# A change to a kernel

A Trainium2 kernel in Tile for eight cores. Each change is traced through the code before it is run; then its result is given, and at the end why.

## The inputs

From the reference program:

~~~python
D_MODEL = 2048
BATCH = 1
SEQ = 256
DEPTH = 2
MIX_WIDTH = D_MODEL
MLSTM_WIDTH = MIX_WIDTH // 2
MLSTM_HEADS = 4
MLSTM_DV = MLSTM_WIDTH // MLSTM_HEADS
MLSTM_DK = MLSTM_DV // 2
MLSTM_CHUNK = 64
POOL_WIDTH = MIX_WIDTH - MLSTM_WIDTH
POOL_WINDOWS = (2, 4, 8, 16)
POOL_GROUP = POOL_WIDTH // len(POOL_WINDOWS)
EVEN_SIZES = (MLSTM_HEADS * MLSTM_DK, MLSTM_HEADS * MLSTM_DK, MLSTM_WIDTH, MLSTM_WIDTH, MLSTM_HEADS, MLSTM_HEADS, POOL_WIDTH)
EVEN_IN = sum(EVEN_SIZES)
GLA_HEADS = 4
GLA_DK_TOTAL = D_MODEL // 2
GLA_DV_TOTAL = D_MODEL
GLA_DK = GLA_DK_TOTAL // GLA_HEADS
GLA_DV = GLA_DV_TOTAL // GLA_HEADS
GLA_GATE_RANK = 16
GLA_TAU = 16.0
GLA_CHUNK = 32
ODD_SIZES = (GLA_DK_TOTAL, GLA_DK_TOTAL, GLA_DV_TOTAL, GLA_DV_TOTAL, GLA_GATE_RANK)
ODD_IN = sum(ODD_SIZES)
PEER_KEYS = 128
PEER_EXPERTS = PEER_KEYS * PEER_KEYS
PEER_HEADS = 8
PEER_QDIM = 256
PEER_HALF = PEER_QDIM // 2
PEER_TOPK = 16
PEER_BLOCK = 128
N_EVEN = (DEPTH + 1) // 2
N_ODD = DEPTH // 2
def setup_float32(seed: int = 0) -> dict:
    key = jax.random.key(0)
    ks = jax.random.split(key, 21)
    f32 = jnp.float32
    def nrm(k, shape, std):
        return jax.random.normal(k, shape, f32) * std
    def gain(k, shape):
        return 1.0 + 0.02 * jax.random.normal(k, shape, f32)
    return {
        'x': jax.random.normal(ks[0], (BATCH, SEQ, D_MODEL), f32),
        'e_norm': gain(ks[1], (N_EVEN, D_MODEL)),
        'e_w_in': nrm(ks[2], (N_EVEN, D_MODEL, EVEN_IN), D_MODEL ** -0.5),
        'e_b_igate': nrm(ks[3], (N_EVEN, MLSTM_HEADS), 0.1),
        'e_b_fgate': 3.0 + nrm(ks[4], (N_EVEN, MLSTM_HEADS), 0.5),
        'e_head_gain': gain(ks[5], (N_EVEN, MLSTM_WIDTH)),
        'e_w_pool': nrm(ks[6], (N_EVEN, len(POOL_WINDOWS), POOL_GROUP, POOL_GROUP), POOL_GROUP ** -0.5),
        'e_pool_scale': gain(ks[7], (N_EVEN, POOL_WIDTH)),
        'e_w_out': nrm(ks[8], (N_EVEN, MIX_WIDTH, D_MODEL), MIX_WIDTH ** -0.5),
        'o_norm': gain(ks[9], (N_ODD, D_MODEL)),
        'o_w_in': nrm(ks[10], (N_ODD, D_MODEL, ODD_IN), D_MODEL ** -0.5),
        'o_w_gate': nrm(ks[11], (N_ODD, GLA_GATE_RANK, GLA_DK_TOTAL), GLA_GATE_RANK ** -0.5),
        'o_b_gate': nrm(ks[12], (N_ODD, GLA_DK_TOTAL), 0.1),
        'o_head_gain': gain(ks[13], (N_ODD, GLA_DV_TOTAL)),
        'o_w_out': nrm(ks[14], (N_ODD, GLA_DV_TOTAL, D_MODEL), GLA_DV_TOTAL ** -0.5),
        'f_norm': gain(ks[15], (DEPTH, D_MODEL)),
        'f_w_q': nrm(ks[16], (DEPTH, D_MODEL, PEER_HEADS * PEER_QDIM), D_MODEL ** -0.5),
        'f_sub_keys': nrm(ks[17], (DEPTH, PEER_HEADS, 2, PEER_KEYS, PEER_HALF), PEER_HALF ** -0.5),
        'f_u': nrm(ks[18], (DEPTH, PEER_EXPERTS, D_MODEL), D_MODEL ** -0.5),
        'f_v': nrm(ks[19], (DEPTH, PEER_EXPERTS, D_MODEL), PEER_HEADS ** -0.5),
        'final_norm': gain(ks[20], (D_MODEL,)),
    }
def setup_float32(seed=0):
    import zlib
    import numpy as np
    out = dict(_drawn_inputs(seed))
    spreads = {}
    factors = {'e_b_igate': 200.0, 'o_head_gain': 28.488, 'final_norm': 23.652}
    for name, (base, spread) in spreads.items():
        noise = np.random.default_rng([zlib.crc32(name.encode()), seed]).standard_normal(out[name].shape)
        drawn = base * np.exp(spread * noise) if base else spread * noise
        out[name] = jnp.asarray(drawn.astype(out[name].dtype))
    for name, factor in factors.items():
        out[name] = (out[name] * factor).astype(out[name].dtype)
    return out
def setup_inputs():
    return {k: jnp.asarray(v).astype(jnp.bfloat16) for k, v in setup_float32(0).items()}
~~~

## The kernel

This version passes the check below. Parts that the changes do not touch are left out, as marked.

~~~python
import numpy as np
import ml_dtypes
from contextlib import ExitStack
import concourse.bass as bass
import concourse.tile as tile
from concourse import mybir
from concourse.kernels.custom_comms.mesh import (
    tile_mesh_allgather_device,
    tile_mesh_alltoall_device,
)
F32 = mybir.dt.float32
BF = mybir.dt.bfloat16
HF = mybir.dt.float16
I32 = mybir.dt.int32
U8 = mybir.dt.uint8
ALU = mybir.AluOpType
AF = mybir.ActivationFunctionType
AX = mybir.AxisListType
RG = [list(range(8))]
EPS = 1e-6
CA, CB, HB = "core_a", "core_b", "hbm"
ALL = (CA, CB, HB)
HD = (CA, CB)
# ... lines 24 to 43 left out
def bc(ap, axis, n):
    a = ap.unsqueeze(axis)
    shape = list(a.shape)
    shape[axis] = n
    return a.broadcast_to(shape)
def kernel(tc, ins, outs):
    nc = tc.nc
    V, S, G, T = nc.vector, nc.scalar, nc.gpsimd, nc.tensor
# ... lines 52 to 55 left out
    def inl(name, arr, dt=np.float32):
        return nc.inline_tensor(np.ascontiguousarray(arr).astype(dt), name=name)
    with es:
        const = es.enter_context(tc.tile_pool(name="const", bufs=1))
        sm = es.enter_context(tc.tile_pool(name="sm", bufs=1))
        act = es.enter_context(tc.tile_pool(name="act", bufs=5))
        wb = es.enter_context(tc.tile_pool(name="wb", bufs=7))
        utp = es.enter_context(tc.tile_pool(name="utp", bufs=11))
        rawp = es.enter_context(tc.tile_pool(name="rawp", bufs=4))
        wk = es.enter_context(tc.tile_pool(name="wk", bufs=2))
        PS = bass.MemoryType.PSUM
        acc = es.enter_context(tc.tile_pool(name="acc", bufs=4, space=PS))
        tpp = es.enter_context(tc.tile_pool(name="tpp", bufs=2, space=PS))
        ms = es.enter_context(tc.tile_pool(name="ms", bufs=2, space=PS))
        def acc_t(dt=F32):
            return acc.tile([128, 512 if dt == F32 else 1024], dt, tag="acc", name="acc")
        def tp_t(dt=BF):
            return tpp.tile([128, 1024], dt, tag="tp", name="tp")
        def ms_t(dt=F32):
            return ms.tile([128, 512 if dt == F32 else 1024], dt, tag="ms", name="ms")
        t2p = es.enter_context(tc.tile_pool(name="t2p", bufs=6))
        xcp = es.enter_context(tc.tile_pool(name="xcp", bufs=2))
        class Carve:
            def __init__(self, name):
                self.t = act_t(name)
                self.o = 0
# ... lines 82 to 96 left out
        def t2_t(name, shape):
            t = t2p.tile([128, 512], F32, tag="t2", name=name)
            n = 1
            for d in shape[1:]:
                n *= d
            a = t[: shape[0], :n]
            if len(shape) == 3:
                a = a.rearrange("p (a b) -> p a b", a=shape[1])
            if len(shape) == 4:
                a = a.rearrange("p (a b c) -> p a b c", a=shape[1], b=shape[2])
            return a
        def act_t(name):
            return act.tile([128, 4128], BF, tag="act", name=name)
        S.preload_act_table_set("natural_log_exp_and_others")
        def ln_set():
            tc.keep_in_program_order(S.preload_act_table_set("natural_log_exp_and_others"))
        def w8_t(name, cols):
            return wb.tile([128, 4096], BF, tag="wb", name=name)[:, : 16 * cols].rearrange("p (k c) -> p k c", k=16)
        bf16 = ml_dtypes.bfloat16
        eye = np.eye(128, dtype=np.float32)
        identb = const.tile([128, 128], BF, name="identb")
        identh = const.tile([128, 128], HF, name="identh")
        identf = const.tile([128, 128], F32, name="identf")
        onesf = const.tile([128, 128], F32, name="onesf")
        onesb = const.tile([128, 8], BF, name="onesb")
        eps_t = const.tile([128, 1], F32, name="eps_t")
        one_t = const.tile([128, 1], F32, name="one_t")
        iotab = const.tile([128, 16], BF, name="iotab")
        iotaw = const.tile([128, 128, 8], BF, name="iotaw")
        iota7 = const.tile([128, 128], I32, name="iota7")
        iota8 = const.tile([128, 256], I32, name="iota8")
        maskneg = const.tile([128, 256], F32, name="maskneg")
        mask64 = const.tile([128, 128], U8, name="mask64")
        bpool = const.tile([128, 2, 256], BF, name="bpool")
        sel = const.tile([128, 16], F32, name="sel")
        xsb = act_t("xsb")[:, :4096].rearrange("p (j d) -> p j d", j=2)
        xin = ins["x"][0].rearrange("(j p) d -> p j d", p=128)
        for j in range(2):
            nc.sync.dma_start(xsb[:, j, :], xin[:, j, :])
        S.dma_start(identb[:], inl("c_eyeb", eye, bf16)[:])
        e_g = const.tile([128, 16], BF, name="e_g")
        S.dma_start(e_g[:], ins["e_norm"][0].rearrange("(n p) -> p n", p=128))
        S.dma_start(identf[:], inl("c_eyef", eye)[:])
        ew = ins["e_w_in"][0].rearrange("(k p) f -> p k f", p=128)
        wzB = w8_t("wzB", 136)
        nc.sync.dma_start(wzB[:, :, 128:136], ew[:, :, 3072:3080])
# ... lines 143 to 151 left out
        wpool = const.tile([128, 2, 128], BF, name="wpool")
        nc.sync.dma_start(wpool[:], ins["e_w_pool"][0, 0].rearrange("(k p) c -> p k c", p=128))
        V.memset(onesf[:], 1.0)
        V.memset(onesb[:], 1.0)
        ones256 = const.tile([128, 256], F32, name="ones256")
# ... lines 157 to 164 left out
        bif = const.tile([128, 2], BF, name="bif")
        G.dma_start(bif[:, 0:1], ins["e_b_igate"][0].partition_broadcast(128))
        G.dma_start(bif[:, 1:2], ins["e_b_fgate"][0].partition_broadcast(128))
        ar = np.arange(256)
        mn = np.where(ar[None, :] >= np.arange(128)[:, None], 0.0, -30000.0)
# ... lines 170 to 172 left out
        for g, w in enumerate((2, 4, 8, 16)):
            for t in range(256):
                lo = max(t + 1 - w, 0)
                bp[g, lo : t + 1, t] = 1.0 / min(t + 1, w)
                bp[g, t, t] -= 1.0
        bpd = inl("c_bpool", bp.reshape(4, 2, 128, 256).transpose(0, 2, 1, 3).reshape(512, 2, 256), bf16)
# ... lines 179 to 181 left out
        colb = const.tile([128, 14], BF, name="colb")
        colf = const.tile([128, 14], F32, name="colf")
        ncol = [0]
        def col_load(ap1d, n):
            o = ncol[0]
            ncol[0] += n
            G.dma_start(colb[:, o : o + n], ap1d.rearrange("(n p) -> p n", p=128))
            return colf[:, o : o + n]
        gain_e = col_load(ins["e_head_gain"][0], 1)
        pscale = col_load(ins["e_pool_scale"][0], 1)
        g_f0 = col_load(ins["f_norm"][0], 2)
        g_f1 = col_load(ins["f_norm"][1], 2)
        g_o = col_load(ins["o_norm"][0], 2)
        g_fin = col_load(ins["final_norm"], 2)
        gain_o = col_load(ins["o_head_gain"][0], 2)
        b_gate = col_load(ins["o_b_gate"][0], 2)
        G.tensor_copy(colf[:], colb[:])
        wgate_b = const.tile([16, 256], BF, name="wgate_b")
        wgate = const.tile([16, 256], F32, name="wgate")
        G.dma_start(wgate_b[:], ins["o_w_gate"][0])
        G.tensor_copy(wgate[:], wgate_b[:])
        G.dma_start(iotab[:], inl("c_iotab", np.tile(np.arange(16), (128, 1)), bf16)[:])
        G.dma_start(iotaw[:], inl("c_iotaw", np.tile(np.repeat(np.arange(128), 8).reshape(1, 128, 8), (128, 1, 1)), bf16)[:])
        G.dma_start(iota7[:], inl("c_iota7", np.tile(np.arange(128), (128, 1)), np.int32)[:])
        G.dma_start(iota8[:], inl("c_iota8", np.tile(ar, (128, 1)), np.int32)[:])
# ... lines 207 to 209 left out
        def rsqrt_cols(dst, src, n):
            lt = wk.tile([128, src.shape[1]], F32, tag="lnt%d" % src.shape[1], name="lnt")
            S.activation(lt[:], src, AF.Ln, bias=eps_t[:], scale=1.0 / n)
            S.activation(dst, lt[:], AF.Exp, scale=-0.5)
        def row_bcast(rs, dt, name):
            ps = ms_t()
            for j in range(2):
                dg = wk.tile([128, 128], F32, tag="dg", name="dg")
                V.tensor_scalar(dg[:], identf[:], rs[:, j : j + 1], None, ALU.mult)
                T.matmul(ps[:, j * 128 : j * 128 + 128], onesf[:], dg[:], start=True, stop=True)
            rb = sm.tile([128, 256], dt, tag="rb%d" % (dt == F32), name=name + "_rb")
            S.copy(rb[:], ps[:, :256])
            return rb
        def qdma(dst, src, pin=True):
            if pin:
                tc.keep_in_program_order(S.dma_start(dst, src))
            else:
                nc.sync.dma_start(dst, src)
        class UT:
            def __init__(self, L):
                self.ud = ins["f_u"][L].rearrange("(b p) d -> p b d", p=128)
                self.n = 0
                self.raw = {}
                self.uts = []
            def loads(self, n, pin=True):
                for _ in range(n):
                    b = len(self.raw)
                    if b < 16:
                        self.raw[b] = rawp.tile([128, 2048], BF, tag="raw", name="raw")
                        qdma(self.raw[b][:], self.ud[:, b, :], pin)
            def fill(self, n, eng="VS"):
                for _ in range(n):
                    if self.n >= 32:
                        return
                    b, q = divmod(self.n, 2)
                    if q == 0:
                        if b not in self.raw:
                            self.loads(min(4, 16 - b))
                        self.uts.append(utp.tile([128, 16, 128], BF, tag="ut", name="ut"))
                    raw, ut = self.raw[b], self.uts[b]
                    tp = tp_t()
                    for kk in range(8):
                        k = q * 8 + kk
                        ins_ = T.transpose(tp[:, kk * 128 : kk * 128 + 128], raw[:, k * 128 : k * 128 + 128], identb[:])
                        if kk == 0:
                            tc.keep_in_program_order(ins_)
                    dst = ut[:, q * 8 : q * 8 + 8, :].rearrange("p k e -> p (k e)")
                    if eng[self.n % len(eng)] == "S":
                        S.copy(dst, tp[:])
                    else:
                        V.tensor_copy(dst, tp[:])
                    self.n += 1
        def peer_w(L):
            wq = w8_t("p%dwq" % L, 256)
            nc.sync.dma_start(wq, ins["f_w_q"][L].rearrange("(k p) f -> p k f", p=128))
            kb = sm.tile([128, 2, 128], BF, tag="kb", name="kb")
            nc.sync.dma_start(kb[:], ins["f_sub_keys"][L, 0].rearrange("s n c -> n s c"))
            return wq, kb
        def peer_k(pw):
            wq, kb = pw
            kT = sm.tile([128, 2, 128], F32, tag="kT", name="kT")
            tp = ms_t(BF)
            for p in range(2):
                i_ = T.transpose(tp[:, p * 128 : p * 128 + 128], kb[:, p, :], identb[:])
                if p == 0:
                    tc.keep_in_program_order(i_)
            V.tensor_copy(kT[:], tp[:, :256].rearrange("p (s n) -> p s n", s=2))
            return wq, kT
        ut0 = UT(0)
        ut1 = UT(1)
        hT = act_t("hT")[:, :4096].bitcast(HF).rearrange("p (k t) -> p k t", k=16)
        for k4 in range(4):
            tp = tp_t()
            for kk in range(4):
                for j in range(2):
                    k = k4 * 4 + kk
                    T.transpose(tp[:, kk * 256 + j * 128 : kk * 256 + j * 128 + 128], xsb[:, j, k * 128 : k * 128 + 128], identb[:])
            V.tensor_tensor(
                hT[:, k4 * 4 : k4 * 4 + 4, :],
                tp[:].rearrange("p (k t) -> p k t", k=4),
                bc(e_g[:, k4 * 4 : k4 * 4 + 4], 2, 256),
                ALU.mult,
            )
        ssx = sm.tile([128, 2], F32, name="ssx")
        junkx = rawp.tile([128, 2048], BF, tag="raw", name="junkx")
        for j in range(2):
            S.activation(junkx[:], xsb[:, j, :], AF.Square, accum_out=ssx[:, j : j + 1])
        junk = sm.tile([128, 512], BF, name="junk")
        rsx = sm.tile([128, 2], F32, name="rsx")
        rsqrt_cols(rsx[:], ssx[:], 2048)
        nrsx = sm.tile([128, 2], F32, name="nrsx")
        V.tensor_scalar(nrsx[:], rsx[:], -1.0, None, ALU.mult)
        rbx = row_bcast(rsx, F32, "x")
        def out_w(wsrc, name):
            wo = w8_t(name, 256)
            nc.sync.dma_start(wo, wsrc)
            return wo
        wo_e = out_w(ins["e_w_out"][0].rearrange("(k p) f -> p k f", p=128), "eo_w")
        pw0 = peer_w(0)
        ut0.loads(4, pin=False)
        ec = Carve("ec")
        sig = ec([128, 2, 128], F32)
        gif = sm.tile([128, 4], F32, name="gif")
        gj = sm.tile([128, 8], F32, name="gj")
        zBs = []
        for j in range(2):
            zB = acc_t()
            for k in range(16):
                T.matmul(zB[:, :136], hT[:, k, j * 128 : j * 128 + 128], wzB[:, k, :], start=k == 0, stop=k == 15)
# ... lines 319 to 323 left out
        xres = xcp.tile([128, 2, 256], F32, tag="xc", name="xres")
        vaug = ec([128, 2, 257], HF)
        V.memset(vaug[:, :, 256:257], 1.0)
        pin = ec([128, 2, 256], HF)
        qkT = ec([128, 2, 256], HF)
        def even_qk():
            for m in range(2):
                ps = acc_t()
                for k in range(16):
                    T.matmul(ps[:, :256], wqk[:, k, m * 128 : m * 128 + 128], hT[:, k, :], start=k == 0, stop=k == 15)
                V.scalar_tensor_tensor(qkT[:, m, :], ps[:, :256], 1.0 if m == 0 else 128.0**-0.5, rbx[:], ALU.mult, ALU.mult)
        def even_v():
            for j in range(2):
                zA = acc_t()
                for k in range(16):
                    T.matmul(zA[:, :256], hT[:, k, j * 128 : j * 128 + 128], wzv[:, k, :], start=k == 0, stop=k == 15)
                S.activation(vaug[:, j, 0:256], zA[:, 0:256], AF.Copy, scale=rsx[:, j : j + 1])
        def even_p():
            for j in range(2):
                zA = acc_t()
                for k in range(16):
                    T.matmul(zA[:, :256], hT[:, k, j * 128 : j * 128 + 128], wzp[:, k, :], start=k == 0, stop=k == 15)
                V.tensor_scalar(pin[:, j, :], zA[:, 0:256], rsx[:, j : j + 1], None, ALU.mult)
        gr = ms_t()
        for g in range(4):
            T.matmul(gr[0:1, g * 128 : g * 128 + 128], gif[:, g : g + 1], identf[:], start=True, stop=True)
        rc = Carve("rc")
        rows = rc([1, 8, 256], F32)
# ... lines 352 to 356 left out
        S.activation(lg, ab, AF.Exp, scale=-1.0)
        S.activation(lg, lg, AF.Ln, bias=one_t[0:1, :])
# ... lines 359 to 363 left out
        S.activation(em, em, AF.Exp, scale=-1.0)
        cps = ms_t()
        for j in range(2):
            T.matmul(cps[:, j : j + 1], ar_[:, j * 128 : j * 128 + 128], one_t[0:1, :], start=True, stop=True)
            T.matmul(cps[:, 2 + j : 3 + j], em[:, j * 128 : j * 128 + 128], one_t[0:1, :], start=True, stop=True)
        cols = sm.tile([128, 4], F32, name="cols")
        V.tensor_copy(cols[:], cps[:, 0:4])
        mps = ms_t()
        T.matmul(mps[:, 0:256], onesf[0:1, :], Mr, start=True, stop=True)
        negM = ec([128, 256], F32)
        S.activation(negM, mps[:, 0:256], AF.Copy, scale=-1.0)
        S.activation(sig, sig, AF.Exp)
        S.activation(sig, sig, AF.Ln, bias=one_t[:])
        S.activation(sig, sig, AF.Exp, scale=-1.0)
        even_v()
        SD = []
        for s in range(2):
# ... lines 381 to 383 left out
            S.activation(dm, dm, AF.Exp)
            ps = acc_t()
            T.matmul(ps[:, :n], qkT[:, 1, s * 128 : s * 128 + 128], qkT[:, 0, s * 128 :], start=True, stop=True)
            sd = wk.tile([128, n], HF, tag="sd%d" % s, name="sd")
            V.tensor_tensor(sd[:], ps[:, :n], dm, ALU.mult)
            SD.append(sd)
        even_p()
        ut0.fill(1, "V")
        ybuf = sm.tile([128, 516], BF, tag="pay", name="ybuf")[:, :512].bitcast(HF)
        hm = ec([128, 2, 128], HF)
        st = sm.tile([128, 2, 4], F32, name="st")
        for j in range(2):
            ps = acc_t()
            T.matmul(ps[:, :257], SD[0][:, j * 128 : j * 128 + 128], vaug[:, 0, :], start=True, stop=j == 0)
            if j:
                T.matmul(ps[:, :257], SD[1][:], vaug[:, 1, :], start=False, stop=True)
            V.tensor_scalar(st[:, j, 0:1], ps[:, 256:257], cols[:, 2 + j : 3 + j], None, ALU.max)
            V.tensor_scalar(st[:, j, 1:2], ps[:, 256:257], -1.0, None, ALU.mult)
# ... lines 402 to 406 left out
            V.scalar_tensor_tensor(hm[:, j, :], ps[:, 0:128], st[:, j, 3:4], sig[:, j, :], ALU.mult, ALU.mult)
        tp = ms_t(HF)
        for j in range(2):
            T.transpose(tp[:, j * 128 : j * 128 + 128], hm[:, j, :], identh[:])
        V.tensor_scalar(ybuf[:, 0:256], tp[:, 0:256], gain_e[:, 0:1], None, ALU.mult)
        mixT = ec([128, 2, 256], HF)
        for ct in range(2):
            ps = acc_t()
            for j in range(2):
                T.matmul(ps[:, :256], pin[:, j, ct * 128 : ct * 128 + 128], bpool[:, j, :], start=j == 0, stop=j == 1)
            V.tensor_copy(mixT[:, ct, :], ps[:, :256])
        ps = acc_t()
# ... lines 419 to 421 left out
        tp = tp_t()
# ... lines 423 to 426 left out
        ut0.fill(2, "VS")
        def gather(dst, src):
            tile_mesh_allgather_device(tc, dst, src, "R p f -> S p R f", replica_groups=RG)
        def out_proj(yall, wo, xold, name):
            xnew = xcp.tile([128, 2, 256], F32, tag="xc", name=name + "_x")
            for i in range(2):
                ps = acc_t()
                n = 0
                for (sl, off, kt) in yall:
                    T.matmul(ps[:, :256], wo[:, kt, i * 128 : i * 128 + 128], sl[:, off : off + 256], start=n == 0, stop=n == 15)
                    n += 1
                V.tensor_tensor(xnew[:, i, :], ps[:, :256], xold[:, i, :], ALU.add)
            return xnew
        def norm_gather(x, gcol, name, dt, fills):
            pay = sm.tile([128, 516], dt, tag="pay", name=name + "_pay")
            sq = sm.tile([128, 2, 256], BF, tag="sq", name=name + "_sq")
            for i in range(2):
                V.tensor_scalar(pay[:, i * 256 : i * 256 + 256], x[:, i, :], gcol[:, i : i + 1], None, ALU.mult)
                S.activation(sq[:, i, :], x[:, i, :], AF.Square)
            ps = ms_t()
            for j in range(2):
                for i in range(2):
                    T.matmul(ps[:, j : j + 1], sq[:, i, j * 128 : j * 128 + 128], onesb[:, 0:1], start=i == 0, stop=i == 1)
            V.tensor_copy(pay[:, 512:516].bitcast(F32), ps[:, 0:2])
            al = act_t(name + "_all").bitcast(dt).rearrange("p (c f) -> p c f", c=8)
            gather(al.bitcast(F32), pay[:].bitcast(F32))
            fills()
            ss = sm.tile([128, 2], F32, tag="ss", name=name + "_ss")
            V.tensor_reduce(ss[:], al[:, :, 512:516].bitcast(F32).rearrange("p c j -> p j c"), AX.X, ALU.add)
            rs = sm.tile([128, 2], F32, tag="rs", name=name + "_rs")
            rsqrt_cols(rs[:], ss[:], 2048)
            return al, rs
        def hk(al, k):
            return al[:, k // 2, (k % 2) * 256 : (k % 2) * 256 + 256]
        def peer(L, x, gcol, pw, ut, fills, mid, steps, post):
            nm = "p%d" % L
            dt = HF if L == 0 else BF
            wq, kT = pw
            al, rs = norm_gather(x, gcol, nm, dt, fills)
            vd = ins["f_v"][L].rearrange("(b p) d -> p b d", p=128)
            vts = []
            def vload(s):
                vts.append(w8_t("vt", 256))
                qdma(vts[s], vd[:, :, s * 256 : s * 256 + 256])
            nrs = sm.tile([128, 2], F32, tag="nrs", name=nm + "nrs")
            V.tensor_scalar(nrs[:], rs[:], -1.0, None, ALU.mult)
            qT = t2_t(nm + "qT", [128, 2, 256])
            for p in range(2):
                ps = acc_t()
                for k in range(16):
                    T.matmul(ps[:, :256], wq[:, k, p * 128 : p * 128 + 128], hk(al, k), start=k == 0, stop=k == 15)
                S.copy(qT[:, p, :], ps[:, :256])
                if p == 0:
                    rb = row_bcast(rs, dt, nm)
            for s in range(5):
                vload(s)
            aln = act_t(nm + "aln")[:, :4096].bitcast(dt).rearrange("p (k t) -> p k t", k=16)
            for c in range(4):
                V.tensor_tensor(
                    aln[:, c * 4 : c * 4 + 4, :].rearrange("p (c i) t -> p c i t", i=2),
                    al[:, c * 2 : c * 2 + 2, 0:512].rearrange("p c (i t) -> p c i t", i=2),
                    bc(bc(rb[:], 1, 2), 1, 2),
# ... lines 489 to 491 left out
            for j in range(2):
                ps = ms_t()
                for p in range(2):
                    T.matmul(ps[:, p * 128 : p * 128 + 128], qT[:, p, j * 128 : j * 128 + 128], kT[:, p, :], start=True, stop=True)
                V.scalar_tensor_tensor(
                    sc[:, j].bitcast(I32),
# ... lines 498 to 503 left out
            top = sm.tile([128, 2, 2, 16], F32, tag="top", name=nm + "top")
            tmp = sm.tile([128, 256], F32, tag="mr", name=nm + "mr")
# ... lines 506 to 511 left out
            cv = sm.tile([128, 2, 16], F32, tag="cv", name=nm + "cv")
# ... lines 513 to 522 left out
            ti = sm.tile([128, 2, 2, 16], I32, tag="ti", name=nm + "ti")
            tib = sm.tile([128, 2, 2, 16], BF, tag="tib", name=nm + "tib")
            V.tensor_scalar(ti[:].rearrange("p a b c -> p (a b c)"), top[:].bitcast(I32).rearrange("p a b c -> p (a b c)"), 127, None, ALU.bitwise_and)
            V.tensor_copy(tib[:], ti[:])
            ij = sm.tile([128, 2, 2, 16], I32, tag="ij", name=nm + "ij")
            ijb = sm.tile([128, 2, 2, 16], BF, tag="ijb", name=nm + "ijb")
# ... lines 529 to 532 left out
            pay = sm.tile([128, 2, 3, 16], BF, tag="lpay", name=nm + "lpay")
            eq = sm.tile([128, 2, 256], BF, tag="eq", name=nm + "eq")
# ... lines 535 to 545 left out
            wx = sm.tile([128, 2, 16], F32, tag="wx", name=nm + "wx")
            wst = sm.tile([128, 2, 4], F32, tag="wst", name=nm + "wst")
            for j in range(2):
                V.tensor_scalar(wst[:, j, 0:1], cv[:, j, 0:1], nrs[:, j : j + 1], None, ALU.mult)
                S.activation(wx[:, j, :], cv[:, j, :], AF.Exp, bias=wst[:, j, 0:1], scale=rs[:, j : j + 1], accum_out=wst[:, j, 1:2])
                V.reciprocal(wst[:, j, 2:3], wst[:, j, 1:2])
                V.tensor_scalar(pay[:, j, 2, :], wx[:, j, :], wst[:, j, 2:3], None, ALU.mult)
            ge = act_t(nm + "ge")[:, :4096].rearrange("p (b t) -> p b t", b=16)
            def u_gemm(lo, hi):
                for b2 in range(lo, hi):
                    ps = acc_t()
                    for b in range(2):
                        for k in range(16):
                            T.matmul(ps[:, b * 256 : b * 256 + 256], ut.uts[b2 * 2 + b][:, k, :], aln[:, k, :], start=k == 0, stop=k == 15)
                    g_ = S.activation(ge[:, b2 * 2 : b2 * 2 + 2, :].rearrange("p b t -> p (b t)"), ps[:], AF.Gelu)
                    tc.keep_in_program_order(g_)
            u_gemm(0, 4)
            ut.fill(32 - ut.n - 4 if ut.n < 28 else 0, "S")
            lall = sm.tile([128, 8, 96], BF, tag="lall", name=nm + "lall")
            gather(lall[:], pay[:].rearrange("p a b c -> p (a b c)"))
            lc = sm.tile([128, 2, 3, 128], BF, tag="lc", name=nm + "lc")
            V.tensor_copy(
                lc[:].rearrange("p j q (h k) -> p (j q) h k", h=8),
                lall[:].rearrange("p h (jq k) -> p jq h k", k=16),
            )
            lt = ms_t(BF)
            for q in range(3):
                for j in range(2):
                    T.transpose(lt[:, q * 256 + j * 128 : q * 256 + j * 128 + 128], lc[:, j, q, :], identb[:])
            L3 = sm.tile([128, 3, 32], BF, tag="L3", name=nm + "L3")
            V.tensor_copy(L3[:], lt[:, :768].rearrange("p (q t) -> p q t", q=3)[:, :, bass.ds(pid * 32, 32)])
            Gs = act_t(nm + "Gs")[:, :4096].rearrange("p (s e t) -> p s e t", s=8, t=32)
            for c in range(4):
                oh1 = t2_t(nm + "oh1", [128, 512]).bitcast(BF).rearrange("p (e t) -> p e t", t=8)
                oh2 = t2_t(nm + "oh2", [128, 512]).bitcast(BF).rearrange("p (e t) -> p e t", t=8)
                V.tensor_tensor(oh2, iotaw[:], bc(L3[:, 1, c * 8 : c * 8 + 8], 1, 128), ALU.is_equal)
                V.tensor_tensor(oh2, oh2, bc(L3[:, 2, c * 8 : c * 8 + 8], 1, 128), ALU.mult)
                V.tensor_tensor(oh1, iotaw[:], bc(L3[:, 0, c * 8 : c * 8 + 8], 1, 128), ALU.is_equal)
                for h in range(2):
                    ps = ms_t()
                    for tt in range(4):
                        T.matmul(ps[:, tt * 128 : tt * 128 + 128], oh2[:, :, h * 4 + tt], oh1[:, :, h * 4 + tt], start=True, stop=True)
                    dst = Gs[:, :, :, c * 8 + h * 4 : c * 8 + h * 4 + 4].rearrange("p s e t -> p t s e")
                    src = ps[:].rearrange("p (t s e) -> p t s e", t=4, s=8)
                    S.copy(dst, src)
            Gr = act_t(nm + "Gr")[:, :4096]
            tile_mesh_alltoall_device(
                tc,
                Gr.rearrange("p (r f) -> p r f", r=8),
                Gs.rearrange("p s e t -> p s (e t)"),
                replica_groups=RG,
            )
            Gv = Gr.rearrange("p (r e t) -> p e r t", r=8, t=32)
            ut.fill(32, "S")
            u_gemm(4, 8)
            ln_set()
            mid()
            vload(5)
            vload(6)
            for b4 in range(4):
                gv_ = ge[:, b4 * 4 : b4 * 4 + 4, :].rearrange("p b (r t) -> p b r t", r=8)
                V.tensor_tensor(gv_, gv_, Gv[:, b4 * 4 : b4 * 4 + 4], ALU.mult)
            y2 = act_t(nm + "y2")[:, :4096].rearrange("p (s f) -> p s f", s=8)
            for s in range(8):
                vt = vts[s]
                ps = acc_t()
                for i in range(2):
                    for b in range(16):
                        T.matmul(ps[:, i * 256 : i * 256 + 256], vt[:, b, i * 128 : i * 128 + 128], ge[:, b, :], start=b == 0, stop=b == 15)
                S.copy(y2[:, s, :], ps[:])
                if s == 0:
                    vload(7)
                steps(s)
            rv = act_t(nm + "rv")[:, :4096].rearrange("p (r f) -> p r f", r=8)
            tile_mesh_alltoall_device(tc, rv, y2, replica_groups=RG)
            post()
            xnew = xcp.tile([128, 2, 256], F32, tag="xc", name=nm + "x")
            for i in range(2):
                ps = acc_t()
                for r in range(8):
                    T.matmul(ps[:, :256], identb[:], rv[:, r, i * 256 : i * 256 + 256], start=r == 0, stop=r == 7)
                V.tensor_tensor(xnew[:, i, :], ps[:, :256], x[:, i, :], ALU.add)
            return xnew
        yall = act_t("yall")[:, :4096].bitcast(HF).rearrange("p (c f) -> p c f", c=8)
        gather(yall, ybuf)
        pw0 = peer_k(pw0)
        ut0.fill(5)
        ut0.loads(4)
        x1 = out_proj([(yall[:, c, :], i * 256, i * 8 + c) for i in range(2) for c in range(8)], wo_e, xres, "eo")
        owd = {}
        def odd_load(s):
            ow = ins["o_w_in"][0].rearrange("(k p) f -> p k f", p=128)
            cols = {
                1: ("q", hd * 256),
                2: ("k", hd * 256 + 1024),
                3: ("r", pid * 256 + 4096),
                4: ("v0", pid * 256 + 2048),
                5: ("v1", hd * 512 - hf * 256 + 2304),
            }
            if s in cols:
                nm_, off = cols[s]
                owd[nm_] = w8_t("ow" + nm_, 256)
                qdma(owd[nm_], ow[:, :, bass.ds(off, 256)])
            if s == 6:
                owd["o"] = w8_t("oo_w", 256)
                qdma(owd["o"], ins["o_w_out"][0].rearrange("(k p) f -> p k f", p=128))
                wgl = sm.tile([128, 16, 16], BF, name="wgl")
                qdma(wgl[:], ow[:, :, 6144:6160])
                owd["gl"] = wgl
        def mid0():
            ut1.loads(4)
        def steps0(s):
            odd_load(s)
        def fills0():
            ut0.loads(4)
            ut0.fill(8, "VSVSVSVV")
        x2 = peer(0, x1, g_f0, pw0, ut0, fills0, mid0, steps0, lambda: ut1.fill(5, "VSVSV"))
        wgl, wq, wkk, wr, wv, wo_o = owd["gl"], owd["q"], owd["k"], owd["r"], (owd["v0"], owd["v1"]), owd["o"]
        def fills_o():
            ut1.fill(3, "VSV")
            ut1.loads(4)
        al, rs = norm_gather(x2, g_o, "od", HF, fills_o)
        rb = row_bcast(rs, F32, "od")
        ps = acc_t()
        for k in range(16):
            T.matmul(ps[0:16, :256], wgl[:, k, :], hk(al, k), start=k == 0, stop=k == 15)
        glT = t2_t("glT", [16, 256])
        V.tensor_tensor(glT, ps[0:16, :256], rb[0:16, :], ALU.mult)
        lsp = ms_t()
        for i in range(2):
            T.matmul(lsp[:, i * 256 : i * 256 + 256], wgate[:, i * 128 : i * 128 + 128], glT, start=True, stop=True)
        lg = t2_t("olg", [128, 2, 256])
        lab = t2_t("olab", [128, 2, 256])
# ... lines 679 to 682 left out
        S.activation(lab, lab, AF.Exp, scale=-1.0)
        S.activation(lab, lab, AF.Ln, bias=one_t[:])
# ... lines 685 to 689 left out
        for m, w in ((0, wq), (1, wkk)):
            for i in range(2):
                ps = acc_t()
                for k in range(16):
                    T.matmul(ps[:, :256], w[:, k, i * 128 : i * 128 + 128], hk(al, k), start=k == 0, stop=k == 15)
                if m == 0:
                    V.scalar_tensor_tensor(qk[:, m, i, :], ps[:, :256], 1.0 / 16.0, rb[:], ALU.mult, ALU.mult)
                else:
                    V.tensor_tensor(qk[:, m, i, :], ps[:, :256], rb[:], ALU.mult)
        pw1 = peer_w(1)
        IT = 1.0 / 16.0
        ex = t2_t("oex", [128, 2, 256])
        xx = t2_t("oxx", [128, 2, 256])
        qA = sm.tile([128, 2, 128], BF, name="qA")
        kA = sm.tile([128, 2, 128], BF, name="kA")
        qB = sm.tile([128, 2, 2, 64], BF, name="qB")
        kB = sm.tile([128, 2, 2, 64], BF, name="kB")
        qD = sm.tile([128, 2, 256], BF, name="qD")
        kD = sm.tile([128, 2, 256], BF, name="kD")
# ... lines 709 to 734 left out
        S.activation(ex3, xx3, AF.Exp, scale=IT)
        V.tensor_tensor(qD[:], qk[:, 0], ex3, ALU.mult)
        ex4 = t2_t("oex4", [128, 2, 256])
        S.activation(ex4, xx3, AF.Exp, scale=-IT)
        V.tensor_tensor(kD[:], qk[:, 1], ex4, ALU.mult)
        attA = sm.tile([128, 128], BF, name="attA")
        ps = ms_t()
        for i in range(2):
            T.matmul(ps[:, :128], kA[:, i], qA[:, i], start=i == 0, stop=i == 1)
        S.copy(attA[:], ps[:, :128])
        att = sm.tile([128, 2, 128], BF, name="att")
        V.memset(att[:], 0.0)
        for s in range(2):
            ps = ms_t()
            for i in range(2):
                T.matmul(ps[0:64, :64], kB[:, i, s, :], qB[:, i, s, :], start=i == 0, stop=i == 1)
            S.copy(att[0:64, s, 64:128], ps[0:64, :64])
            ps = ms_t()
            for i in range(2):
# ... lines 754 to 756 left out
        nrs = sm.tile([128, 2], F32, name="onrs")
        V.tensor_scalar(nrs[:], rs[:], -1.0, None, ALU.mult)
        for j in range(2):
            ps = acc_t()
            for k in range(16):
                T.matmul(ps[:, :256], hk(al, k)[:, j * 128 : j * 128 + 128], wr[:, k, :], start=k == 0, stop=k == 15)
            er = wk.tile([128, 256], F32, tag="er", name="er")
# ... lines 764 to 769 left out
        for j in range(2):
            ps = acc_t()
            for h in range(2):
                for k in range(16):
                    T.matmul(ps[:, h * 256 : h * 256 + 256], hk(al, k)[:, j * 128 : j * 128 + 128], wv[h][:, k, :], start=k == 0, stop=k == 15)
            S.activation(vv[:, j, :], ps[:], AF.Copy, scale=rs[:, j : j + 1])
        ut1.fill(4, "VS")
        ob = sm.tile([128, 2, 256], BF, name="oob")
        st2 = sm.tile([128, 2, 2], F32, name="st2")
        for j in range(2):
            ps = acc_t()
            if j == 0:
                T.matmul(ps[:], att[:, 0, :], vv[:, 0, :], start=True, stop=True)
            else:
                T.matmul(ps[:], attA[:], vv[:, 0, :], start=True, stop=False)
                T.matmul(ps[:], att[:, 1, :], vv[:, 1, :], start=False, stop=True)
            S.activation(junk[:, :512], ps[:], AF.Square, accum_out=st2[:, j, 0:1])
            rsqrt_cols(st2[:, j, 1:2], st2[:, j, 0:1], 512)
            V.scalar_tensor_tensor(ob[:, j, :], ps[:, :256], st2[:, j, 1:2], sil[:, j, :], ALU.mult, ALU.mult)
        yo = sm.tile([128, 516], BF, tag="pay", name="yo")[:, :512]
        tp = ms_t(BF)
        for i in range(2):
            for j in range(2):
                T.transpose(tp[:, i * 256 + j * 128 : i * 256 + j * 128 + 128], ob[:, j, i * 128 : i * 128 + 128], identb[:])
        for i in range(2):
            V.tensor_scalar(yo[:, i * 256 : i * 256 + 256], tp[:, i * 256 : i * 256 + 256], gain_o[:, i : i + 1], None, ALU.mult)
        yall2 = act_t("yall2")[:, :4096].rearrange("p (c f) -> p c f", c=8)
        gather(yall2, yo)
        pw1 = peer_k(pw1)
        ut1.fill(4)
        ut1.loads(4)
        x3 = out_proj([(yall2[:, c, :], i * 256, c * 2 + i) for c in range(8) for i in range(2)], wo_o, x2, "oo")
        def fills1():
            ut1.loads(4)
            ut1.fill(7, "VSVSVSV")
        x4 = peer(1, x3, g_f1, pw1, ut1, fills1, lambda: None, lambda s: None, lambda: None)
        fb = sm.tile([128, 2, 256], BF, name="fb")
        sq = sm.tile([128, 2, 256], BF, tag="sq", name="fsq")
        for i in range(2):
            V.tensor_scalar(fb[:, i, :], x4[:, i, :], g_fin[:, i : i + 1], None, ALU.mult)
            S.activation(sq[:, i, :], x4[:, i, :], AF.Square)
        pay = sm.tile([128, 516], BF, tag="pay", name="fpay")
        ps = ms_t()
# ... lines 813 to 815 left out
        V.tensor_copy(pay[:, 512:516].bitcast(F32), ps[:, 0:2])
        tp = ms_t(BF)
        for j in range(2):
            for i in range(2):
                T.transpose(tp[:, j * 256 + i * 128 : j * 256 + i * 128 + 128], fb[:, i, j * 128 : j * 128 + 128], identb[:])
        V.tensor_copy(pay[:, 0:512], tp[:, 0:512])
        fal = act_t("fal").rearrange("p (c f) -> p c f", c=8)
        gather(fal.bitcast(F32), pay[:].bitcast(F32))
        ss = sm.tile([128, 2], F32, tag="ss", name="fss")
        V.tensor_reduce(ss[:], fal[:, :, 512:516].bitcast(F32).rearrange("p c j -> p j c"), AX.X, ALU.add)
        rs = sm.tile([128, 2], F32, tag="rs", name="frs")
# ... lines 827 to 829 left out
        for j in range(2):
            for h in range(2):
                src = fal[:, h * 4 : h * 4 + 4, j * 256 : j * 256 + 256]
                if h:
                    S.activation(fo[:, j, 4:8], src, AF.Copy, scale=rs[:, j : j + 1])
                else:
                    V.tensor_scalar(fo[:, j, 0:4], src, rs[:, j : j + 1], None, ALU.mult)
                nc.sync.dma_start(od[:, j, h * 4 : h * 4 + 4], fo[:, j, h * 4 : h * 4 + 4])
~~~

## The check

Each version is built for the chip and then run in the instruction-level simulator with its race detector on. The run must end, and the outputs must be finite and agree with the reference within bounds. A version can fail by a data race, a semaphore race, a deadlock, NaN or inf, wrong values, a read of memory that it has not written, or a refusal by the build. The simulator fills memory that was never written with NaN and refuses most reads of bytes that still belong to an earlier tile. Tile gives a tile its slot at its first write; tiles of one tag take their slots in the order in which the code first writes them, while other ready work may be reordered; a deadlock over slots is found when the kernel is built.

## Change 1, to the kernel above

~~~diff
--- before.py
+++ after.py
@@ -220,8 +220,11 @@
             rb = sm.tile([128, 256], dt, tag="rb%d" % (dt == F32), name=name + "_rb")
             S.copy(rb[:], ps[:, :256])
             return rb
-        def qdma(dst, src, pin=True):
-            if pin:
+        def pn(i_):
+            tc.keep_in_program_order(i_)
+            return i_
+        def qdma(dst, src, hold=True):
+            if hold:
                 tc.keep_in_program_order(S.dma_start(dst, src))
             else:
                 nc.sync.dma_start(dst, src)
@@ -231,12 +234,12 @@
                 self.n = 0
                 self.raw = {}
                 self.uts = []
-            def loads(self, n, pin=True):
+            def loads(self, n, hold=True):
                 for _ in range(n):
                     b = len(self.raw)
                     if b < 16:
                         self.raw[b] = rawp.tile([128, 2048], BF, tag="raw", name="raw")
-                        qdma(self.raw[b][:], self.ud[:, b, :], pin)
+                        qdma(self.raw[b][:], self.ud[:, b, :], hold)
             def fill(self, n, eng="VS"):
                 for _ in range(n):
                     if self.n >= 32:
@@ -251,11 +254,10 @@
                     for kk in range(8):
                         k = q * 8 + kk
                         ins_ = T.transpose(tp[:, kk * 128 : kk * 128 + 128], raw[:, k * 128 : k * 128 + 128], identb[:])
-                        if kk == 0:
-                            tc.keep_in_program_order(ins_)
+                        tc.keep_in_program_order(ins_)
                     dst = ut[:, q * 8 : q * 8 + 8, :].rearrange("p k e -> p (k e)")
                     if eng[self.n % len(eng)] == "S":
-                        S.copy(dst, tp[:])
+                        tc.keep_in_program_order(S.copy(dst, tp[:]))
                     else:
                         V.tensor_copy(dst, tp[:])
                     self.n += 1
@@ -306,7 +308,7 @@
             return wo
         wo_e = out_w(ins["e_w_out"][0].rearrange("(k p) f -> p k f", p=128), "eo_w")
         pw0 = peer_w(0)
-        ut0.loads(4, pin=False)
+        ut0.loads(4, hold=False)
         ec = Carve("ec")
         sig = ec([128, 2, 128], F32)
         gif = sm.tile([128, 4], F32, name="gif")
@@ -551,16 +553,17 @@
                 V.reciprocal(wst[:, j, 2:3], wst[:, j, 1:2])
                 V.tensor_scalar(pay[:, j, 2, :], wx[:, j, :], wst[:, j, 2:3], None, ALU.mult)
             ge = act_t(nm + "ge")[:, :4096].rearrange("p (b t) -> p b t", b=16)
-            def u_gemm(lo, hi):
-                for b2 in range(lo, hi):
-                    ps = acc_t()
-                    for b in range(2):
-                        for k in range(16):
-                            T.matmul(ps[:, b * 256 : b * 256 + 256], ut.uts[b2 * 2 + b][:, k, :], aln[:, k, :], start=k == 0, stop=k == 15)
-                    g_ = S.activation(ge[:, b2 * 2 : b2 * 2 + 2, :].rearrange("p b t -> p (b t)"), ps[:], AF.Gelu)
-                    tc.keep_in_program_order(g_)
-            u_gemm(0, 4)
-            ut.fill(32 - ut.n - 4 if ut.n < 28 else 0, "S")
+            def u_gemm(b2):
+                ps = acc_t()
+                for b in range(2):
+                    for k in range(16):
+                        pn(T.matmul(ps[:, b * 256 : b * 256 + 256], ut.uts[b2 * 2 + b][:, k, :], aln[:, k, :], start=k == 0, stop=k == 15))
+                pn(S.activation(ge[:, b2 * 2 : b2 * 2 + 2, :].rearrange("p b t -> p (b t)"), ps[:], AF.Gelu))
+            for b2 in range(4):
+                u_gemm(b2)
+            n0 = ut.n
+            ut.fill(24 - n0)
+            ut.loads(4)
             lall = sm.tile([128, 8, 96], BF, tag="lall", name=nm + "lall")
             gather(lall[:], pay[:].rearrange("p a b c -> p (a b c)"))
             lc = sm.tile([128, 2, 3, 128], BF, tag="lc", name=nm + "lc")
@@ -571,23 +574,25 @@
             lt = ms_t(BF)
             for q in range(3):
                 for j in range(2):
-                    T.transpose(lt[:, q * 256 + j * 128 : q * 256 + j * 128 + 128], lc[:, j, q, :], identb[:])
+                    pn(T.transpose(lt[:, q * 256 + j * 128 : q * 256 + j * 128 + 128], lc[:, j, q, :], identb[:]))
             L3 = sm.tile([128, 3, 32], BF, tag="L3", name=nm + "L3")
             V.tensor_copy(L3[:], lt[:, :768].rearrange("p (q t) -> p q t", q=3)[:, :, bass.ds(pid * 32, 32)])
             Gs = act_t(nm + "Gs")[:, :4096].rearrange("p (s e t) -> p s e t", s=8, t=32)
             for c in range(4):
                 oh1 = t2_t(nm + "oh1", [128, 512]).bitcast(BF).rearrange("p (e t) -> p e t", t=8)
                 oh2 = t2_t(nm + "oh2", [128, 512]).bitcast(BF).rearrange("p (e t) -> p e t", t=8)
+                if c % 2 == 0:
+                    u_gemm(4 + c // 2)
                 V.tensor_tensor(oh2, iotaw[:], bc(L3[:, 1, c * 8 : c * 8 + 8], 1, 128), ALU.is_equal)
                 V.tensor_tensor(oh2, oh2, bc(L3[:, 2, c * 8 : c * 8 + 8], 1, 128), ALU.mult)
                 V.tensor_tensor(oh1, iotaw[:], bc(L3[:, 0, c * 8 : c * 8 + 8], 1, 128), ALU.is_equal)
                 for h in range(2):
                     ps = ms_t()
                     for tt in range(4):
-                        T.matmul(ps[:, tt * 128 : tt * 128 + 128], oh2[:, :, h * 4 + tt], oh1[:, :, h * 4 + tt], start=True, stop=True)
+                        pn(T.matmul(ps[:, tt * 128 : tt * 128 + 128], oh2[:, :, h * 4 + tt], oh1[:, :, h * 4 + tt], start=True, stop=True))
                     dst = Gs[:, :, :, c * 8 + h * 4 : c * 8 + h * 4 + 4].rearrange("p s e t -> p t s e")
                     src = ps[:].rearrange("p (t s e) -> p t s e", t=4, s=8)
-                    S.copy(dst, src)
+                    pn(S.copy(dst, src))
             Gr = act_t(nm + "Gr")[:, :4096]
             tile_mesh_alltoall_device(
                 tc,
@@ -596,8 +601,9 @@
                 replica_groups=RG,
             )
             Gv = Gr.rearrange("p (r e t) -> p e r t", r=8, t=32)
-            ut.fill(32, "S")
-            u_gemm(4, 8)
+            ut.fill(32, "SV")
+            u_gemm(6)
+            u_gemm(7)
             ln_set()
             mid()
             vload(5)
@@ -611,8 +617,8 @@
                 ps = acc_t()
                 for i in range(2):
                     for b in range(16):
-                        T.matmul(ps[:, i * 256 : i * 256 + 256], vt[:, b, i * 128 : i * 128 + 128], ge[:, b, :], start=b == 0, stop=b == 15)
-                S.copy(y2[:, s, :], ps[:])
+                        pn(T.matmul(ps[:, i * 256 : i * 256 + 256], vt[:, b, i * 128 : i * 128 + 128], ge[:, b, :], start=b == 0, stop=b == 15))
+                pn(S.copy(y2[:, s, :], ps[:]))
                 if s == 0:
                     vload(7)
                 steps(s)
@@ -648,11 +654,12 @@
                 qdma(owd[nm_], ow[:, :, bass.ds(off, 256)])
             if s == 6:
                 owd["o"] = w8_t("oo_w", 256)
-                qdma(owd["o"], ins["o_w_out"][0].rearrange("(k p) f -> p k f", p=128))
+            if s == -1:
                 wgl = sm.tile([128, 16, 16], BF, name="wgl")
                 qdma(wgl[:], ow[:, :, 6144:6160])
                 owd["gl"] = wgl
         def mid0():
+            odd_load(-1)
             ut1.loads(4)
         def steps0(s):
             odd_load(s)
@@ -663,6 +670,7 @@
         wgl, wq, wkk, wr, wv, wo_o = owd["gl"], owd["q"], owd["k"], owd["r"], (owd["v0"], owd["v1"]), owd["o"]
         def fills_o():
             ut1.fill(3, "VSV")
+            qdma(owd["o"], ins["o_w_out"][0].rearrange("(k p) f -> p k f", p=128))
             ut1.loads(4)
         al, rs = norm_gather(x2, g_o, "od", HF, fills_o)
         rb = row_bcast(rs, F32, "od")
~~~

### Trace

1. The diff, hunk by hunk.
 - Hunk 1: new helper `pn`, which pins and returns an instruction; the `qdma` argument `pin` becomes `hold`.
 - Hunk 2: `UT.loads` takes `hold` and passes it on (tag "raw", 4 slots).
 - Hunk 3: in `fill`, all eight transposes are pinned, and the ScalarE copy out of `tp` is pinned (tag "tp", 2 PSUM slots).
 - Hunk 4: the first `ut0.loads` uses the renamed argument.
 - Hunk 5: `u_gemm` takes one index and pins its matmuls (tag "acc", 4 slots) and its Gelu; the fill after it stops at 24; four raw loads follow.
 - Hunk 6: the `lt` transposes, one-hot matmuls and `Gs` copies are pinned; `u_gemm(4)` and `u_gemm(5)` move into the `c` loop.
 - Hunk 7: `ut.fill(32, "SV")`, then `u_gemm(6)` and `u_gemm(7)`.
 - Hunk 8: the `y2` matmuls and copies are pinned.
 - Hunks 9 and 10: the `wgl` load moves to `mid0`, the `oo_w` load to `fills_o` (tag "wb", 7 slots).

2. Names. `pn` is defined inside `kernel` before `UT`, and its later users are closures of the same function. `pin` also names the tile `pin = ec([128, 2, 256], HF)`; the argument was local, so the rename changes nothing there. Both keyword callers, `self.loads(min(4, 16 - b))` and `ut0.loads(4, hold=False)`, match the new signature.

3. What the pin can mean is constrained by the version that passes. `fills0` runs `ut0.loads(4)` before `ut0.fill(8, "VSVSVSVV")`. The loads were already pinned on S, and the first transpose of each fill was pinned on T. If pins were ordered across engines, the load that needs raw 4 released would precede the transposes that release raw 4, and the passing kernel could not build. If a pinned instruction also held back unpinned ones of its engine, the unpinned `S.copy` would have been stuck behind the loads. So pinned instructions of one engine, written one right after another as the S loads and copies of `fills0` are, are likely ordered among themselves. `S.dma_start`, the Gelu and `ln_set` are all pinned S instructions.

4. Which raw tiles are live at `fills0`? `ut0.loads(4, hold=False)` makes raw 0..3. The fills `fill(1, "V")`, `fill(2, "VS")` and `fill(5)` bring `self.n` to 1, 3, 8, which covers blocks 0..3 exactly. Then `ut0.loads(4)` makes raw 4..7. `junkx` and raw 0..3 have had their last readers, so raw 4..7 hold all four "raw" slots. The pinned S order so far is the copies at n = 1, 3, 5, 7 and then the loads of raw 4..7. The copy at n = 7 needs only transposes of raw 3, loaded on sync, so this stretch closes.

5. `fills0`, first line: `ut0.loads(4)`. `len(self.raw)` is 8, so S gets the pinned loads of raw 8, 9, 10, 11. With four slots, raw 8 and 9 need two of raw 4..7 released, and raw 10 and 11 need the other two. Nothing has read raw 4..7 yet; their readers are in the next line.

6. `fills0`, second line: `fill(8, "VSVSVSVV")`, n = 8..15, raw block n // 2. The engine is `eng[self.n % 8]`: n = 8 V, 9 S, 10 V, 11 S, 12 V, 13 S, 14 V, 15 V. The changed line is `tc.keep_in_program_order(S.copy(dst, tp[:]))`. So the S copies at n = 9, 11, 13 now come after the loads of raw 8..11 in the pinned S order. Can the transposes reach raw 6 and 7 without those copies?

7. By hand, with two "tp" slots.
 - n = 8: transposes of raw 4, V copy, slot released.
 - n = 9: transposes of raw 4, slot held, because its S copy waits for the load of raw 11. Raw 4 is released, so raw 8 may load.
 - n = 10: raw 5 in the other slot, V copy, slot released.
 - n = 11: raw 5 takes that slot, and its S copy waits too. Raw 5 is released, so raw 9 may load.
 - n = 12: raw 6 needs a "tp" slot. Both are held, by n = 9 and n = 11.
 Strict alternation of slots would only stop earlier, at n = 11.

8. The cycle: the load of raw 10 needs raw 6 or raw 7 released; both need the transposes at n = 12 and later, which need a "tp" slot; a slot needs the S copy of n = 9 or 11; that copy is pinned after the loads of raw 10 and 11. No other engine can help, since `eng` fixes the copy on S. Before the change the copy was unpinned and could be placed ahead of the loads, which is what let this order build. The suspicion is confirmed, on the step 3 reading that a pinned DMA issue and a pinned copy on S share one order.

9. Could a spare slot break it? `rawp` has `bufs=4` and `tpp` has `bufs=2`; the diff changes neither. The "tp" tiles of `hT` and of `xres` precede and are released by their readers; they add no slot. The cycle stands.

10. `fills1` has the same shape. ut1 reaches n = 5, 8, 12, 16, with raw 8..11 loaded. `ut1.loads(4)` pins raw 12..15 before `fill(7, "VSVSVSV")`, where n = 17 and 19 copy on S (indices 3 and 5). Their two "tp" tiles stay held, n = 20 (raw 10) cannot start, and raw 14 waits for raw 10 or 11. That is a second cycle, later in the code.

11. The fill inside `peer`. There `ut.fill(24 - n0)` precedes `ut.loads(4)`, so for ut0 (n0 = 16) the copies of n = 16..23 come before raw 12..15 on S. The order there is safe. `u_gemm(0..3)` reads ut 0..7, so "ut" slots for blocks 11..15 free in time out of 11.

12. Interleaved `u_gemm(4)` and `u_gemm(5)` read ut 8..11, written by fills through n = 23. The pinned T order puts those fills first. The `ge` ranges are disjoint per `b2`, and all eight are written before the `Gv` multiply.

13. Weight moves. `odd_load(-1)` misses `cols` and writes `wgl` before its use after `peer`. `oo_w` is declared at `s == 6` and first written in `fills_o`, when q, k, r, v0, v1 hold five of seven "wb" slots and the `vt` tiles can be released. `out_proj` reads it later. No unwritten read appears.

14. Weighing. Operands and dtypes are unchanged, and no manual semaphore is added, so a data or semaphore race is unlikely. The `fills0` cycle follows from slot counts and the pinned S order and does not depend on timing; `fills1` would repeat it. The body of `keep_in_program_order` is not printed, and that is the remaining doubt. The forecast is that the build stops with a slot deadlock around the raw 10 load in `fills0`.

Verdict before the run: it deadlocks (chance of passing: 8 in 100).

### Result

The version deadlocked.

~~~text
concourse.bass_interp.DeadlockException: Deadlock detected!
Tile tp_740 (needed by I-741, InstMatmult from kernel.py::256) is waiting for a slot of tag 'tp' (without tag= or offset=, a tile's tag is its name) of pool 'tpp' (bufs=2); all of that tag's slots are held by tp_708, tp_729.
Tile raw_693 (needed by I-694, InstDMACopy from kernel.py::228) is waiting for a slot of tag 'raw' (without tag= or offset=, a tile's tag is its name) of pool 'rawp' (bufs=4); all of that tag's slots are held by raw_629, raw_631, raw_689, raw_691.
If the tiles on a line above must be live at the same time, raise bufs= for their tag or give some of them another tag.
Core 0, ins I-696, InstDMACopy from kernel.py::228 deadlocked waiting for instruction I-694, InstDMACopy from kernel.py::228 to start in instruction I-696
Core 0, ins I-717, InstTensorCopy from kernel.py::260 deadlocked waiting for instruction I-696, InstDMACopy from kernel.py::228 to start in instruction I-717
Core 0, ins I-738, InstTensorCopy from kernel.py::260 deadlocked waiting for instruction I-717, InstTensorCopy from kernel.py::260 to start in instruction I-738
Core 0, ins I-742, InstMatmult from kernel.py::256 deadlocked waiting for instruction I-741, InstMatmult from kernel.py::256 to start in instruction I-742
Core 0, ins I-743, InstMatmult from kernel.py::256 deadlocked waiting for instruction I-742, InstMatmult from kernel.py::256 to start in instruction I-743
Core 0, ins I-745, InstMatmult from kernel.py::256 deadlocked waiting for instruction I-742, InstMatmult from kernels/t
~~~

## Trying a fix

Steps 7 and 8 found it: raw_693 is raw 10, I-696 the raw 11 load, I-717 and I-738 the copies at n = 9 and 11 holding tp_708 and tp_729, and tp_740 is n = 12. Step 10's fills1 repeats it; the message's last line is cut.

~~~diff
--- before.py
+++ after.py
@@ -665,6 +665,6 @@
             odd_load(s)
         def fills0():
+            ut0.fill(8, "VSVSVSVV")
             ut0.loads(4)
-            ut0.fill(8, "VSVSVSVV")
         x2 = peer(0, x1, g_f0, pw0, ut0, fills0, mid0, steps0, lambda: ut1.fill(5, "VSVSV"))
         wgl, wq, wkk, wr, wv, wo_o = owd["gl"], owd["q"], owd["k"], owd["r"], (owd["v0"], owd["v1"]), owd["o"]
@@ -809,5 +809,4 @@
         x3 = out_proj([(yall2[:, c, :], i * 256, c * 2 + i) for c in range(8) for i in range(2)], wo_o, x2, "oo")
         def fills1():
-            ut1.loads(4)
             ut1.fill(7, "VSVSVSV")
         x4 = peer(1, x3, g_f1, pw1, ut1, fills1, lambda: None, lambda s: None, lambda: None)
~~~

In fills0 the copies at n = 9, 11, 13 precede the raw 8 to 11 loads. In layer 1 the loads in peer fetch raw 12 to 15 after n = 23. The new risk is the twelfth ut tile: its pinned S copy at n = 22 waits for u_gemm(0), which needs only unpinned S work. The left-out lines and the other new pins could still hide a second fault, but the counted slots suffice. Chance of passing: 77 in 100.

The patched version passed the check.

The patch cures the fault: each layer's loads now follow work that releases "raw" slots. It gives up requesting raw 8 to 11 ahead of `fills0`' copies, and raw 12 to 15 before `peer(1)`'s first GEMMs: they are now requested after `u_gemm(3)`. The forecast's "needs only unpinned S work" is false: `u_gemm(0)` reads ut blocks 0 and 1, which the pinned S copies at n = 1 and 3 of `ut1.fill(5, "VSVSV")` help to write. No run tested the `fills1` hunk alone, nor the patched version on a chip.

## Why change 1 failed

The rule comes from the message, where a held ScalarE copy waits for an `InstDMACopy` to start: instructions of one engine passed to `tc.keep_in_program_order` and written one right after another on it, as here, start in the order written, DMA issues and copies alike. In the kernel before the change the copy was not held, so it could start ahead of the loads and release its "tp" slot.

On a chip. The build stops while the instructions are being ordered, so no program exists and nothing reaches a chip.

The trace in hindsight. The forecast was right. Step 6 decided it, by placing the held copies after the loads, and steps 7 and 8 hold: they walked the slots to the pair the message names.

Step 2 has a slip in "Both keyword callers": `self.loads(min(4, 16 - b))` passes no keyword, so only `ut0.loads(4, hold=False)` depends on the new name.

Step 3 rested on an inference, since the body of `keep_in_program_order` is not printed. The message settles that a held DMA issue and a held copy on S share one order. It bears out the claim about different engines too: raw 8 and 9 (raw_689, raw_691) have slots, so held TensorE transposes written after I-694 and I-696 were placed while those two loads had not started.

Step 10's second cycle was not run, as the first stops the build. The patched version does not have it: `fills1` no longer asks for loads, and `ut.loads(4)` in `peer` requests raw 12..15 after n = 23, when raw 8..11 are all read.

To carry over. When an instruction that releases a slot is newly held in program order on an engine, check whether a held instruction written earlier on that engine, here a DMA load, waits for a slot that only work behind the newly held one can free: count both tags' slots, here four "raw" and two "tp".
